# A change to a kernel

A Trainium2 kernel in raw Bass. Each change is traced through the code before it is run; then its result is given, and at the end why.

## The inputs

From the reference program:

~~~python
D_MODEL = 1024
BATCH = 1
SEQ = 512
DEPTH = 1
DEC_BATCH = 1
DEC_SEQ = 32
PAST_LEN = 128
CHUNK = 64
QBLOCK = 128
H_D = 4
DK_D = 64
DV_D = 128
H_R = 4
DK_R = 128
DV_R = 128
MIX_WIDTH = H_D * DV_D + H_R * DV_R
IN_COLS = 2 * H_D * 2 * DK_D + H_D * DV_D + 2 * H_R * DK_R + 2 * H_R * DV_R
N_MEM = 256
H_X = 4
HD_X = D_MODEL // H_X
PEER_HEADS = 8
N_KEYS = 128
N_EXPERTS = N_KEYS * N_KEYS
PEER_TOPK = 16
D_KEY = 256
PEER_BLOCK = 256
EPS = 1e-6
kernel_name = 'hybrid_diffattn_retnet_peer_stream_step'
_drawn_inputs = setup_inputs
def setup_inputs(seed: int = 0) -> dict:
    key = jax.random.key(seed)
    ks = jax.random.split(key, 32)
    nrm = lambda k, shape, s: jax.random.normal(k, shape, jnp.float32) * s
    gain = lambda k, shape: 1.0 + 0.01 * jax.random.normal(k, shape, jnp.float32)
    return {
        'x_prompt': nrm(ks[0], (BATCH, SEQ, D_MODEL), 1.0),
        'x_sample': nrm(ks[1], (DEC_BATCH, DEC_SEQ, D_MODEL), 1.0),
        'mem_prompt': nrm(ks[2], (BATCH, N_MEM, D_MODEL), 1.0),
        'cache_da_k': nrm(ks[3], (DEPTH, DEC_BATCH, PAST_LEN, H_D, 2, DK_D), 1.0),
        'cache_da_v': nrm(ks[4], (DEPTH, DEC_BATCH, PAST_LEN, H_D, DV_D), 1.0),
        'state_ret': nrm(ks[5], (DEPTH, DEC_BATCH, H_R, DK_R, DV_R), 1.0),
        'cache_mem_k': nrm(ks[6], (DEPTH, DEC_BATCH, N_MEM, H_X, HD_X), 1.0),
        'cache_mem_v': nrm(ks[7], (DEPTH, DEC_BATCH, N_MEM, H_X, HD_X), 1.0),
        'g_mix': gain(ks[8], (DEPTH, D_MODEL)),
        'w_in': nrm(ks[9], (DEPTH, D_MODEL, IN_COLS), D_MODEL ** -0.5),
        'lam_q1': nrm(ks[10], (DEPTH, DK_D), 0.1),
        'lam_k1': nrm(ks[11], (DEPTH, DK_D), 0.1),
        'lam_q2': nrm(ks[12], (DEPTH, DK_D), 0.1),
        'lam_k2': nrm(ks[13], (DEPTH, DK_D), 0.1),
        'g_da': gain(ks[14], (DEPTH, H_D, DV_D)),
        'g_ret': gain(ks[15], (DEPTH, H_R, DV_R)),
        'w_out': nrm(ks[16], (DEPTH, MIX_WIDTH, D_MODEL), MIX_WIDTH ** -0.5),
        'g_cross': gain(ks[17], (DEPTH, D_MODEL)),
        'g_mem': gain(ks[18], (DEPTH, D_MODEL)),
        'w_xq': nrm(ks[19], (DEPTH, D_MODEL, D_MODEL), D_MODEL ** -0.5),
        'w_xk': nrm(ks[20], (DEPTH, D_MODEL, D_MODEL), D_MODEL ** -0.5),
        'w_xv': nrm(ks[21], (DEPTH, D_MODEL, D_MODEL), D_MODEL ** -0.5),
        'w_xo': nrm(ks[22], (DEPTH, D_MODEL, D_MODEL), D_MODEL ** -0.5),
        'g_ffn': gain(ks[23], (DEPTH, D_MODEL)),
        'w_pq': nrm(ks[24], (DEPTH, D_MODEL, PEER_HEADS * D_KEY), D_MODEL ** -0.5),
        'peer_k1': nrm(ks[25], (DEPTH, PEER_HEADS, N_KEYS, D_KEY // 2), (D_KEY // 2) ** -0.5),
        'peer_k2': nrm(ks[26], (DEPTH, PEER_HEADS, N_KEYS, D_KEY // 2), (D_KEY // 2) ** -0.5),
        'peer_u': nrm(ks[27], (DEPTH, N_EXPERTS, D_MODEL), D_MODEL ** -0.5),
        'peer_v': nrm(ks[28], (DEPTH, N_EXPERTS, D_MODEL), PEER_HEADS ** -0.5),
        'g_final': gain(ks[29], (D_MODEL,)),
    }
def setup_inputs(seed=0):
    import zlib
    import numpy as np
    out = dict(_drawn_inputs(seed))
    spreads = {}
    factors = {'g_mix': 2.877,
     'lam_q1': 5.719,
     'g_da': 19.953,
     'g_ret': 5.601,
     'g_cross': 8.0,
     'g_mem': 5.785,
     'g_ffn': 29.264,
     'g_final': 34.167,
     'cache_da_k': 7.273,
     'cache_da_v': 8.0}
    for name, (base, spread) in spreads.items():
        noise = np.random.default_rng([zlib.crc32(name.encode()), seed]).standard_normal(out[name].shape)
        drawn = base * np.exp(spread * noise) if base else spread * noise
        out[name] = __import__('jax').numpy.asarray(drawn.astype(out[name].dtype))
    for name, factor in factors.items():
        out[name] = (out[name] * factor).astype(out[name].dtype)
    return out
~~~

## The kernel

This version passes the check below. Parts that the changes do not touch are left out, as marked.

~~~python
from contextlib import ExitStack
import numpy as np
import concourse.bass as bass
from concourse import mybir
ALU = mybir.AluOpType
ACT = mybir.ActivationFunctionType
AX_X = mybir.AxisListType.X
F32 = mybir.dt.float32
F32R = mybir.dt.float32r
BF16 = mybir.dt.bfloat16
U32 = mybir.dt.uint32
P = 128
D = 1024
C = D // P
# ... lines 15 to 21 left out
PAST = 128
CHUNK = 64
MEM = 256
PH = 8
KEYS = 128
TOPK = 16
EPS = 1e-6
LAM_INIT = 0.8 - 0.6
NEG = -1e30
FLOOR = -3.0e38
SLOPE8, G_DA, G_RET, GAMMA_L, GAMMA_LS, TAIL, TAIL_S = range(7)
NPAR = 8
QD, KD, VD, QR, KR, VR, GR = range(7)
NB_IN = 7
MK, MV, XQ = 0, 2, 4
NB_X = 6
SLOTS = 7
(U_MK0, U_QR, U_KR, U_MK1, U_VR, U_VRT, U_GR, U_MV, U_KT, U_QD, U_KD, U_VD, U_VDT,
 TURN) = 0, 1, 3, 5, 6, 8, 10, 12, 14, 16, 18, 20, 22, 24
U_FIRST = 8
def block_number(i, b):
    return i * 7 + {QD: 0, KD: 1, VD: 2, KR: 3, QR: 4, VR: 5, GR: 6}[b]
HALF_SLOT = {QD: 0, KD: 1, VD: 0, KR: 1, QR: 0, VR: 0, GR: 1}
N_WO = 7 * HEADS
N_XQ = N_WO + C
N_XO = N_XQ + 2 * HEADS
FRONT = N_XO + C
S_QR, S_MK0, S_KR, S_MK1, S_VR, S_GR, S_MV0 = range(7)
S_MV1, S_QD, S_KD, S_VD = range(4)
RAW_SLOT = {QD: S_QD, KD: S_KD, VD: S_VD, QR: S_QR, KR: S_KR, VR: S_VR, GR: S_GR}
XO_SLOT = [4, 5, 2, 3, 0, 1, 2, 3]
XO_TURN = [HEADS + 5, HEADS + 5] + [2 * HEADS + 3] * 4 + [2 * HEADS + 4] * 2
PQ_TURN = [2 * HEADS + 4, 2 * HEADS + 4, 2 * HEADS + 5, 2 * HEADS + 5]
GROUP = 4
TOK8 = 8
CTOK = GROUP * TOK8
ND = TP
NG = T - ND
NCHUNK = ND // CTOK
U1_GROUPS = 1
EXP_AFTER = (1, 7, 13, 20)
LOW_EVERY = 4.6
ZEROS = 64
ZROW = TP * KEYS * KEYS // (ZEROS * P)
ZW = 256
# ... lines 67 to 72 stand in the diff
PER_TURN = 4
FIRST_TURN = 3
class Plan:
    def __init__(self, nc, start):
        self.nc, self.end, self.start_of = nc, start, {}
    def place(self, name, shape, dt=F32):
        at = -(-self.end // 32) * 32
        self.start_of[name] = at
        self.end = at + (2 if dt == BF16 else 4) * int(np.prod(shape[1:]))
        return self.nc.alloc_sbuf_tensor_at(name, shape, dt, offset=at)
class Steps:
    def __init__(self, eng, sem):
        self.eng, self.sem, self.here = eng, sem, 0
    def restart(self):
        self.eng.sem_clear(self.sem)
        self.here = 0
    def link(self, ins):
        ins.then_inc(self.sem, 1)
        self.here += 1
        self.eng.wait_ge(self.sem, self.here)
def encoder_step(nc, d):
    with ExitStack() as whole:
        def sem(name):
            return whole.enter_context(nc.semaphore(name))
        plan = Plan(nc, nc.sbuf_base)
        xT = plan.place("xT", [P, C, T])
        sq = plan.place("sq", [P, 2, T])
        sq_sum = plan.place("sq_sum", [P, T])
        rms = plan.place("rms", [P, T])
        ident = plan.place("ident", [P, P])
        ones = plan.place("ones", [P, P])
        eps = plan.place("eps", [P, 2])
        gains = plan.place("gains", [P, 5, C])
        par = plan.place("par", [P, HEADS, NPAR])
        iota = plan.place("iota", [P, P])
        table = plan.place("table", [P, 1])[:]
        lam_in = plan.place("lam_in", [P, 4, DK])
        lam = plan.place("lam", [P, 4])
        wring = plan.place("wring", [P, SLOTS, C, P])
        bank = [whole.enter_context(nc.psum_tensor(f"bank{b}", [P, 512], F32)) for b in range(8)]
        x_landed = [sem(f"x_landed{p}") for p in range(4)]
        const_landed = sem("const_landed")
        w_landed = [sem(f"w_landed{s}") for s in range(SLOTS)]
        sq_ready, sq_used, rms_ready = sem("sq_ready"), sem("sq_used"), sem("rms_ready")
        sums_ready = sem("sums_ready")
        h_ready = sem("h_ready")
        vec, passed = sem("vec_steps"), sem("waits_passed")
        lam_ready = sem("lam_ready")
        out_stored = sem("out_stored")
        in_done, in_taken = sem("in_done"), sem("in_taken")
        cache_landed = sem("cache_landed")
        s_ready, s_taken, max_ready, e_ready = sem("s_ready"), sem("s_taken"), sem("max_ready"), sem("e_ready")
        a_ready, at_ready, at_taken, pv_ready, pv_taken = (
            sem("a_ready"), sem("at_ready"), sem("at_taken"), sem("pv_ready"), sem("pv_taken"))
        par_ready = sem("par_ready")
        dsq_ready, dss_ready, drms_ready, mixed_ready = (
            sem("dsq_ready"), sem("dss_ready"), sem("drms_ready"), sem("mixed_ready"))
        inner_ready, im_ready = sem("inner_ready"), sem("im_ready")
        u_ready, st_ready, ro_ready, ro_copied, mean_ready, oc_ready = (
            sem("u_ready"), sem("st_ready"), sem("ro_ready"), sem("ro_copied"), sem("mean_ready"),
            sem("oc_ready"))
        kd_stored, vd_stored, st_stored = sem("kd_stored"), sem("vd_stored"), sem("st_stored")
        wo_done, wo_taken = sem("wo_done"), sem("wo_taken")
        xo_done, xo_taken = sem("xo_done"), sem("xo_taken")
        mem_landed = sem("mem_landed")
        x_done, x_taken = sem("x_done"), sem("x_taken")
        mk_landed, cmk_landed, mv_landed, cmv_landed = (
            sem("mk_landed"), sem("cmk_landed"), sem("mv_landed"), sem("cmv_landed"))
        xq_ready = sem("xq_ready")
        xs_ready, xmax_ready, xe_ready, xp_ready, xt_ready, xt_taken, xpv_ready, xpv_taken = (
            sem("xs_ready"), sem("xmax_ready"), sem("xe_ready"), sem("xp_ready"), sem("xt_ready"),
            sem("xt_taken"), sem("xpv_ready"), sem("xpv_taken"))
        mk_stored, mv_stored = sem("mk_stored"), sem("mv_stored")
        unit_done, unit_taken = sem("unit_done"), sem("unit_taken")
        hi_ready, lo_ready = sem("hi_ready"), sem("lo_ready")
        hc_ready, hhi_ready = sem("hc_ready"), sem("hhi_ready")
        pk_landed = [sem("pk_landed0"), sem("pk_landed1")]
        sc_ready, sc_taken = sem("sc_ready"), sem("sc_taken")
        dif_ready, gexp_ready, head_ready = sem("dif_ready"), sem("gexp_ready"), sem("head_ready")
# ... lines 152 to 157 stand in the diff
        ag_landed = [sem("ag_landed0"), sem("ag_landed1")]
        w_ready, y_ready, y_taken = sem("w_ready"), sem("y_ready"), sem("y_taken")
        low_ready = sem("low_ready")
        diag_ready, spread_ready, xg_ready = sem("diag_ready"), sem("spread_ready"), sem("xg_ready")
        samp_ready, shuf_landed, sact_landed = sem("samp_ready"), sem("shuf_landed"), sem("sact_landed")
        row_landed = [sem(f"row_landed{p}") for p in range(RING)]
        row_used, acc_ready = sem("row_used"), sem("acc_ready")
        ys_ready, xs_added, sqs_ready, sums_s_ready, rms_s_ready = (
            sem("ys_ready"), sem("xs_added"), sem("sqs_ready"), sem("sums_s_ready"), sem("rms_s_ready"))
        halves = Plan(nc, plan.end)
        hs = [halves.place(n, [P, C, T], F32R) for n in ("h_hi", "h_lo")]
        us01 = [halves.place(n, [P, 2, C, P], F32R) for n in ("u_hi", "u_lo")]
        front = Plan(nc, halves.end)
        def fr(name, shape, dt=F32):
            return front.place(name, shape, dt)
        dist = fr("dist", [P, TP])
        dist_s = fr("dist_s", [P, PAST + TS])
        decay = fr("decay", [P, HEADS, P])
        cross_scale = fr("cross_scale", [P, HEADS, P])
        mixedT = fr("mixedT", [P, C, T])
        memT = fr("memT", [P, C, MEM])
        memn = fr("memn", [P, C, MEM])
        hp = fr("hp", [P, NPAR])
        qdT, kdT, qrT, krT, grT = (fr(n, [P, T]) for n in ("qdT", "kdT", "qrT", "krT", "grT"))
        vd, vr, kn = (fr(n, [P, NT, P]) for n in ("vd", "vr", "kn"))
        ck, cv, st_in = fr("ck", [P, PAST]), fr("cv", [P, P]), fr("st_in", [P, P])
        S = fr("S", [P, 2, 2, TP])
        mx, nmx, rs, ri = (fr(n, [P, 2, 2]) for n in ("mx", "nmx", "rs", "ri"))
        aT = fr("aT", [P, TP])
        od = fr("od", [P, T])
        sqo = fr("sqo", [P, T])
        rmo = fr("rmo", [P, T])
        qs = fr("qs", [P, T])
        im = fr("im", [P, TP + TS])
        st = fr("st", [P, NT, P])
        ro = fr("ro", [P, T])
        mkT, mv = fr("mkT", [P, 2, MEM]), fr("mv", [P, 2, MEM])
        cmk, cmv = fr("cmk", [P, 2, MEM]), fr("cmv", [P, 2, MEM])
        xqT = fr("xqT", [P, 2, T])
        E = fr("E", [P, 2, MEM])
        eT = fr("eT", [P, MEM])
        xm, xn, xr = (fr(n, [P, 2]) for n in ("xm", "xn", "xr"))
        vT = xqT[:, 0]
        assert front.end <= ZEROS_AT
        zeros = Plan(nc, ZEROS_AT).place("zeros", [P, ZW])
        first = Plan(nc, halves.end)
        us23 = [first.place(n, [P, 2, C, P], F32R) for n in ("u_hi_2", "u_lo_2")]
        us = [[us01[k][:, q] for q in range(2)] + [us23[k][:, q] for q in range(2)] for k in range(2)]
        late_at = first.end
        spare = Plan(nc, plan.start_of["wring"] + 4 * 4 * C * P)
# ... lines 208 to 254 left out
        vrow = after_hs.place("vrow", [P, RING, D])
# ... lines 256 to 259 left out
        w_hi = late.place("w_hi", [P, RING, ND], F32R)
        w_lo = late.place("w_lo", [P, RING, ND], F32R)
# ... lines 262 to 276 left out
        def half(h):
            return slice(h * HT, (h + 1) * HT)
        def tile_cols(t):
            return slice(TILES[t][0], TILES[t][0] + TILES[t][1])
# ... lines 281 to 301 left out
        def _(sp):
# ... lines 303 to 311 left out
            def weights(slot, src):
                sp.dma_start(wring[:, slot], src).then_inc(w_landed[slot], 16)
            def turn_weights(h, b, slot):
                weights(slot, d["w_in"][h, b])
            for b, slot in ((QD, S_QD), (KD, S_KD), (VD, S_VD)):
                turn_weights(0, b, slot)
# ... lines 318 to 465 left out
            def load_keys(slot, src):
                sp.dma_start(pk[:, slot], src).then_inc(pk_landed[slot], 16)
# ... lines 468 to 474 left out
            with sp.Fori(0, PH // 2 - 1) as i:
                for j in range(2):
                    for s in range(2):
                        b = 2 * j + s
                        sp.wait_ge(lo_ready, i * 4 + (FRONT + b + 1))
# ... lines 480 to 484 left out
            for b in range(4):
                sp.wait_ge(lo_ready, FRONT + NPQ - 4 + b + 1)
                weights(b, d["u"][0, b])
            def made_low(g, j, pooled):
                if pooled:
                    sp.wait_ge(lo_ready, g * GROUP + (FRONT + NPQ + j + 1))
                else:
                    sp.wait_ge(low_ready, g * GROUP + (j + 1 - POOL_TILES))
            def first_group(g, table, nxt, pooled):
                for j in range(GROUP):
# ... lines 495 to 497 left out
                    sp.wait_ge(unit_taken, (g * GROUP + j) * 2 + (4 + 2 * NPQ + 2))
# ... lines 499 to 514 left out
            def second_tiles(g, nxt):
                for j in range(GROUP):
                    sp.wait_ge(low_ready, g * GROUP + (KEYS + j + 1 - POOL_TILES))
# ... lines 518 to 536 left out
        def _(pool):
            def low(n, slot, dst, hi):
                pool.wait_ge(hi_ready, n + 1)
                pool.tensor_tensor(dst, wring[:, slot], hi.bitcast(F32), ALU.subtract).then_inc(lo_ready, 1)
            def low_block(n, raw, slot):
                low(n, raw, us[1][slot], us[0][slot])
            def low_odd(before):
                for c in range(1, C, 2):
                    pool.wait_ge(hhi_ready, C * before + c + 1)
                    pool.tensor_tensor(hs[1][:, c], mixedT[:, c], hs[0][:, c].bitcast(F32),
                                       ALU.subtract).then_inc(odd_ready, 1)
            def low_mixed(first, chunks):
                for k, c in enumerate(chunks):
                    pool.wait_ge(mixed_high, first + k + 1)
                    pool.tensor_tensor(hs[1][:, c], mixedT[:, c], hs[0][:, c].bitcast(F32),
                                       ALU.subtract).then_inc(mixed_low, 1)
# ... lines 553 to 579 left out
            for j in range(4):
                low_block(FRONT + j, j, j % 2)
                if j == 0:
                    low_odd(2)
            with pool.Fori(0, NPQ // 4 - 1) as i:
                for j in range(4):
                    low_block(i * 4 + (FRONT + 4 + j), j, j % 2)
# ... lines 587 to 602 left out
            with pool.Fori(0, U1_GROUPS) as i:
                for j in range(GROUP):
                    low_block(i * GROUP + (FRONT + NPQ + j), j, j)
# ... lines 606 to 608 left out
            for k in range(KG):
                to, src = slice(NG * k, NG * k + NG), slice(STEPS * k, STEPS * k + STEPS)
# ... lines 611 to 614 left out
            def gather_row(j):
                pool.indirect_dma_start(
                    out=vrow[:, j % RING], out_offset=None,
                    in_=d["v"].rearrange("g j k c n -> (g j k) (c n)"),
                    in_offset=bass.IndirectOffsetOnAxis(ap=eidx[:, j:j + 1], axis=0),
                ).then_inc(row_landed[j % RING], 16)
            pool.wait_ge(unit_done, 4 + 2 * (NPQ + KEYS))
            for j in range(RING):
# ... lines 623 to 631 left out
            for j in range(RING, STEPS):
                pool.wait_ge(row_used, j - RING + 1)
                gather_row(j)
        @block.tensor
        def _(pe):
# ... lines 637 to 658 left out
            def halves_ready(n):
                pe.wait_ge(hi_ready, n + 1)
                pe.wait_ge(lo_ready, n + 1)
            def product(out, slot, c, h, first, last):
                return passes(out, us[0][slot][:, c], us[1][slot][:, c], hs[0][:, c, half(h)],
                              hs[1][:, c, half(h)], first, last)
            def as_normed(outs, slot, k, before, done):
                for c in range(C):
                    chunk_normed(k, before, c)
                    for h in range(2):
                        m = product(outs[h][:, 0:HT], slot, c, h, c == 0, c == C - 1)
# ... lines 670 to 686 left out
            def memory_keys(i, u, slot):
                pe.wait_ge(w_landed[slot], i * 32 + 32)
                pe.wait_ge(in_taken, room(i, u))
                for c in range(C):
                    m = pe.matmul(bank[u % 2][:, 0:MEM], wring[:, slot, c], memn[:, c], start=c == 0, stop=c == C - 1)
                m.then_inc(in_done, 1)
            def memory_values(i, b, slot, turn):
                pe.wait_ge(w_landed[slot], turn)
                pe.wait_ge(in_taken, room(i, U_MV + b))
                for mt in range(2):
                    for c in range(C):
                        m = pe.matmul(bank[b][:, mt * P:(mt + 1) * P], memn[:, c, mt * P:(mt + 1) * P],
                                      wring[:, slot, c], start=c == 0, stop=c == C - 1)
                m.then_inc(in_done, 1)
            def scores(i, t):
# ... lines 702 to 706 left out
                for m_ in range(2):
                    ps = slice(DK * m_, DK * m_ + DK)
# ... lines 709 to 828 left out
            def output_unit(n, taken, done, b, slot, h, chunks, last_ready):
                halves_ready(b + n)
                pe.wait_ge(taken, b * 2 + (h + 1))
                for c in chunks:
                    if c in last_ready:
                        pe.wait_ge(last_low, last_ready[c])
                    m = product(bank[h][:, 0:HT], slot, c, h, c == 0, c == C - 1)
                if C - 1 in chunks:
                    m.then_inc(done, 1)
            def output_projection(n, taken, done, begun, last_ready):
# ... lines 839 to 842 left out
                with pe.Fori(0, C // 2 - 1) as i:
                    for slot in range(2):
                        for h in range(2):
                            output_unit(n, taken, done, i * 2 + (2 + slot), slot, h, range(C), {})
# ... lines 847 to 937 left out
            def unit(n, j, h, slot):
                pe.wait_ge(unit_taken, n * 2 + (h + 1))
                out = bank[(2 * j + h) % 4][:, 0:HT]
                for c in range(C):
                    m = product(out, slot, c, h, c == 0, c == C - 1)
                m.then_inc(unit_done, 1)
            with pe.Fori(0, PH // 2) as i:
                for j in range(2):
                    for s in range(2):
                        if j == 0 and s == 0:
                            pe.wait_ge(unit_taken, i * 8 + 2)
                            halves_ready(i * 4 + FRONT)
                            as_normed(bank[0:2], 0, NORM_FFN, 2, unit_done)
                        else:
                            halves_ready(i * 4 + (FRONT + 2 * j + s))
# ... lines 953 to 963 left out
            def first_products(g, j, pooled):
                pe.wait_ge(hi_ready, g * GROUP + (FRONT + NPQ + j + 1))
                if pooled:
                    pe.wait_ge(lo_ready, g * GROUP + (FRONT + NPQ + j + 1))
                else:
                    pe.wait_ge(low_ready, g * GROUP + (j + 1 - POOL_TILES))
                for h in range(2):
                    unit(g * GROUP + (NPQ + j), j, h, j)
# ... lines 972 to 978 left out
            def weighed(b, s, first, last):
                return passes(bank[b][:, 0:ND], us[0][s][:, b], us[1][s][:, b], w_hi[:, s], w_lo[:, s], first, last)
            def second_ready(x):
                pe.wait_ge(low_ready, x + (KEYS + 1 - POOL_TILES))
# ... lines 983 to 989 left out
            for b in (4, 5, 6, 7, 0, 1, 2, 3):
                if b == 0:
                    pe.wait_ge(unit_taken, 4 + 2 * (NPQ + KEYS))
# ... lines 993 to 1026 left out
        def _(act):
# ... lines 1028 to 1040 left out
            def split_high(slot, landed, dst_slot):
                act.wait_ge(w_landed[slot], landed)
                act.activation(us[0][dst_slot], wring[:, slot], ACT.Copy).then_inc(hi_ready, 1)
# ... lines 1044 to 1048 left out
            def high_halves(k):
                for c in range(C):
                    act.wait_ge(hc_ready, C * k + c + 1)
                    act.activation(hs[0][:, c], mixedT[:, c], ACT.Copy).then_inc(hhi_ready, 1)
            def high_mixed(c):
                act.activation(hs[0][:, c], mixedT[:, c], ACT.Copy).then_inc(mixed_high, 1)
# ... lines 1055 to 1080 left out
            def unit(n, dst, src, fn=ACT.Copy, scale=1.0):
                act.wait_ge(in_done, n)
                act.activation(dst, src, fn, scale=scale).then_inc(in_taken, 1)
            def unit_T(n, dst, fn=ACT.Copy, scale=1.0, first=0):
# ... lines 1085 to 1089 left out
            def mixer_turn(i, last):
# ... lines 1091 to 1099 left out
                def turned(t):
                    rows = TILES[t][1]
                    act.wait_ge(at_ready, i * NT + (t + 1))
                    if t < 4:
                        a = act.activation(aT[:, 0:(t + 1) * P], bank[4][:, 0:(t + 1) * P], ACT.Copy)
                    else:
                        act.activation(aT[:, 0:rows], bank[4][:, 0:rows], ACT.Copy)
                        a = act.activation(aT[0:TS, P:P + rows], bank[4][0:TS, P:P + rows], ACT.Copy)
# ... lines 1108 to 1151 left out
                act.activation(kn[:, 0:4].rearrange("p t n -> p (t n)"), bank[0][:], ACT.Copy,
                               scale=hp[:, TAIL:TAIL + 1])
                act.activation(kn[0:TS, 4], bank[1][0:TS, 0:P], ACT.Copy,
# ... lines 1155 to 1168 left out
                act.activation(ro[:, 0:TP], bank[2][:], ACT.Copy)
                act.activation(ro[:, TP:T], bank[3][:, 0:TS], ACT.Copy).then_inc(ro_copied, 1)
# ... lines 1171 to 1213 left out
            def query_unit(turn, k):
                b, h = k // 2, k % 2
                act.wait_ge(x_done, turn * 4 + (k + 1))
                act.activation(xq_next[b][:, half(h)], bank[h][:, 0:HT], ACT.Copy).then_inc(x_taken, 1)
            def block_after(turn, b):
                split_high(XQ + b, turn * 16 + 16 * (HEADS + 2), b)
            def cross_head(i, last):
# ... lines 1221 to 1226 left out
                def xturned(t):
                    rows = TILES[t][1]
                    act.wait_ge(xt_ready, i * NT + (t + 1))
                    act.activation(eT[:].rearrange("p (k n) -> p k n", k=2)[:, :, 0:rows],
                                   bank[4][:, 0:2 * P].rearrange("p (k n) -> p k n", k=2)[:, :, 0:rows],
                                   ACT.Copy).then_inc(xt_taken, 1)
# ... lines 1233 to 1246 left out
                        xexp(t + 2)
                        next_queries(t + 1)
                    if t % 2 and not last:
                        block_after(i + 1, t // 2)
            for k in range(4):
                query_unit(0, k)
                if k % 2:
                    block_after(0, k // 2)
            with act.Fori(0, HEADS - 1) as i:
                cross_head(i, False)
            cross_head(HEADS - 1, True)
            act.wait_ge(xpv_taken, 2 + HEADS * NT)
            for c in CROSS_LAST:
                high_mixed(c)
            blocks = [(XO_SLOT[b], 16 * XO_TURN[b]) for b in range(2, C)]
            output_highs(NORM_FFN, xo_taken, xo_done, blocks + [(0, 16 * PQ_TURN[0]), None])
            def high(free, slot, landed, dst):
                act.wait_ge(w_landed[slot], landed)
                act.wait_ge(unit_done, free)
                act.activation(dst, wring[:, slot], ACT.Copy).then_inc(hi_ready, 1)
            high_halves(2)
            with act.Fori(0, PH // 2) as i:
                for j in range(2):
                    for s in range(2):
                        b = 2 * j + s
                        high(i * 8 + (2 * b + 4), (b + 1) % 4, i * 16 + 16 * (PQ_TURN[(b + 1) % 4] + (b == 3)), us[0][(b + 1) % 2])
                        for h in range(2):
                            act.wait_ge(unit_done, i * 8 + (4 + 2 * b + h + 1))
                            act.activation(qpT[:, s, half(h)], bank[(2 * b + h) % 4][:, 0:HT],
                                           ACT.Copy).then_inc(unit_taken, 1)
                    act.wait_ge(sc_ready, i * 2 + (j + 1))
                    mine = sc[:, bass.ds(i * 2 + j, 1)].rearrange("p h s t n -> p (h s) t n")
                    for s in range(2):
                        act.activation(mine[:, s, 0:4].rearrange("p t n -> p (t n)"), bank[4 + s][:], ACT.Copy)
                    act.activation(mine[0:TS, :, 4], bank[6][0:TS, 0:2 * P].rearrange("p (s n) -> p s n", s=2),
                                   ACT.Copy).then_inc(sc_taken, 1)
            def next_high(g, j):
                s = (j + RING - 1) % RING
                high(g * 8 + 2 * (NPQ + j + RING - 1) - 2, s,
                     g * 16 + 16 * (PQ_TURN[s] + NPQ // 4 + (j + RING - 1) // RING), us[0][s])
            for n in range(1, RING - 1):
                high(4 + 2 * NPQ, n, 16 * (PQ_TURN[n] + NPQ // 4), us[0][n])
            def gelu(g, j):
                for h in range(2):
                    act.wait_ge(unit_done, (g * GROUP + (NPQ + j)) * 2 + (4 + h + 1))
                    if h == 0:
# ... lines 1293 to 1300 stand in the diff
                mine = gexp[:, 2 * pair:2 * pair + 2].rearrange("p h t k -> p (h t k)")
                act.activation(mine, mine, ACT.Exp).then_inc(gexp_ready, 1)
# ... lines 1303 to 1309 stand in the diff
                gate_exp(pair)
                g = end
            groups(g, KEYS // GROUP - 1 - g)
            def w_high(x, s, p):
# ... lines 1314 to 1320 stand in the diff
            w_high(1, 1, 1)
            activations(g, 3)
            with act.Fori(0, KEYS // GROUP - 1) as i:
                for j in range(GROUP):
                    next_high(i + KEYS // GROUP, j)
                    w_high(i * GROUP + (j + 2), (j + 2) % RING, j % 2)
            next_high(2 * KEYS // GROUP - 1, 0)
            for j in range(2):
                w_high(KEYS - 2 + j, 2 + j, j)
            act.activation(table, eps[:, 0:1], ACT.Sqrt)
            for c in range(C):
                act.wait_ge(y_taken, c + 1)
                squares(C * NORM_FINAL + c, xT[:, c, 0:ND], ND, c % 2)
            act.wait_ge(xs_added, 1)
            act.activation(sq_s[:], xT[:, :, ND:T], ACT.Square).then_inc(sqs_ready, 1)
            act.wait_ge(h_ready, C * NORM_FINAL)
            act.wait_ge(sums_ready, NORM_FINAL + 1)
            act.activation(rms4[:], bank[6][:, 0:TP // P], ACT.Sqrt, scale=1.0 / D, bias=eps[:, 0:1]).then_inc(rms_ready, 1)
            for c in range(C):
                a = act.activation(xg[:, c], xT[:, c, ND:T], ACT.Copy, scale=gains[:, NORM_FINAL, c:c + 1])
            a.then_inc(xg_ready, 1)
            act.wait_ge(sums_s_ready, 1)
            act.activation(rms[:, ND:T], bank[1][:, 0:NG], ACT.Sqrt, scale=1.0 / D,
                           bias=eps[:, 0:1]).then_inc(rms_s_ready, 1)
        @block.vector
        def _(dve):
            step = Steps(dve, vec)
            def add_squares(chunk, n, parity):
                dve.wait_ge(sq_ready, chunk + 1)
                dve.tensor_tensor(sq_sum[:, 0:n], sq_sum[:, 0:n], sq[:, parity, 0:n], ALU.add).then_inc(sq_used, 1)
                dve.wait_ge(sq_used, chunk + 3)
            def no_squares():
                step.link(dve.memset(sq_sum[:], 0))
            def normed(k, src, dst, n):
                dve.wait_ge(rms_ready, k + 1)
                step.link(dve.reciprocal(rms[:, 0:n], rms[:, 0:n]))
                for c in range(C):
                    dve.scalar_tensor_tensor(out=dst[:, c], in0=src[:, c], scalar=gains[:, k, c:c + 1],
                                             in1=rms[:, 0:n], op0=ALU.mult, op1=ALU.mult).then_inc(h_ready, 1)
                if k != NORM_FINAL:
                    no_squares()
            def normed_halves(k, before):
                dve.wait_ge(rms_ready, k + 1)
                step.link(dve.reciprocal(rms[:], rms[:]))
                def low_half(c):
                    dve.wait_ge(hhi_ready, C * before + c + 1)
                    dve.tensor_tensor(hs[1][:, c], mixedT[:, c], hs[0][:, c].bitcast(F32),
                                      ALU.subtract).then_inc(h_ready, 2)
# ... lines 1369 to 1375 left out
            def low_last(c, high):
                dve.wait_ge(mixed_high, high)
                dve.tensor_tensor(hs[1][:, c], mixedT[:, c], hs[0][:, c].bitcast(F32),
                                  ALU.subtract).then_inc(last_low, 1)
# ... lines 1380 to 1395 left out
            step.link(dve.tensor_tensor(lam[:, 0:1], lam[:, 3:4], lam[:, 2:3], ALU.subtract))
# ... lines 1397 to 1507 left out
                    dve.tensor_scalar(xn[0:rows, t % 2:t % 2 + 1], xm[0:rows, t % 2:t % 2 + 1],
                                      -(D // HEADS) ** -0.5, None, ALU.mult).then_inc(xmax_ready, 1)
                def xnorm(t):
                    rows = TILES[t][1]
                    dve.wait_ge(xe_ready, i * NT + (t + 2))
                    r = xr[0:rows, t % 2:t % 2 + 1]
                    step.link(dve.reciprocal(r, r))
                    dve.tensor_scalar(E[0:rows, t % 2], E[0:rows, t % 2], r, None, ALU.mult).then_inc(xp_ready, 1)
                def xoutput(t):
                    rows = TILES[t][1]
                    dve.wait_ge(xpv_ready, i * NT + (t + 1))
                    dve.tensor_scalar(mixedT[:, bass.ds(i * 2, 2), tile_cols(t)],
                                      bank[5 + t % 2][:, 0:2 * P].rearrange("p (b n) -> p b n", b=2)[:, :, 0:rows],
                                      1.0, None, ALU.mult).then_inc(xpv_taken, 1)
                xmax(0)
                xmax(1)
                for t in range(NT):
                    xnorm(t)
                    if t + 2 < NT:
                        xmax(t + 2)
                    if t >= 1:
                        xoutput(t - 1)
                if not last:
                    queries(i + 1)
                xoutput(NT - 1)
            with dve.Fori(0, HEADS - 1) as i:
                cross_head(i, False)
            cross_head(HEADS - 1, True)
            for k, c in enumerate(CROSS_LAST):
                low_last(c, C + len(CROSS_EARLY) + k + 1)
            residual(NORM_FFN, xo_done, xo_taken)
            results_stored(dve)
            step.restart()
            normed_halves(NORM_FFN, 2)
            for x in (v16, i16, c16, p16):
                a = step.link(dve.memset(x[:], 0))
            def top16(vals, idx, src, spare):
                step.link(dve.max(vals[:, 0:8], src))
                step.link(dve.max_index(idx[:, 0:8], vals[:, 0:8], src))
                step.link(dve.match_replace(spare, vals[:, 0:8], src, FLOOR))
                step.link(dve.max(vals[:, 8:16], spare))
                step.link(dve.max_index(idx[:, 8:16], vals[:, 8:16], spare))
            step.link(dve.tensor_tensor_reduce(out=scr[:, 0:P], in0=ident[:], in1=iota[:], scale=1.0, scalar=0.0,
                                               op0=ALU.mult, op1=ALU.add, accum_out=number[:]))
            for t in range(NT):
                step.link(dve.tensor_scalar(tokf[:, t:t + 1], number[:], float(t * P), None, ALU.add))
# ... lines 1554 to 1565 stand in the diff
                dve.tensor_scalar(scores_now[:, :, 0:4], sc[:, p, :, 0:4], 1.0, None, ALU.mult)
                step.link(dve.tensor_scalar(scores_now[0:TS, :, 4], sc[0:TS, p, :, 4], 1.0, None, ALU.mult))
                for s in range(2):
                    for t in range(NT):
                        rows = TILES[t][1]
                        top16(v16[0:rows, s, t], i16[0:rows, s, t], scores_now[0:rows, s, t], scr[0:rows, 0:KEYS])
                        yield 1.8
                for t in range(NT):
                    rows = TILES[t][1]
                    step.link(dve.tensor_tensor(cand[0:rows],
                                                v16[0:rows, 0, t][:, :, None].to_broadcast([rows, TOPK, TOPK]),
                                                v16[0:rows, 1, t][:, None, :].to_broadcast([rows, TOPK, TOPK]),
                                                ALU.add))
                    top16(c16[0:rows, t], p16[0:rows, t], cand[0:rows].rearrange("p a b -> p (a b)"),
                          scr[0:rows, :])
                    yield 2.9
                of_p = p16[:].rearrange("p t k -> p (t k)")
                dve.tensor_scalar(rank[:, 0], of_p, 4, None, ALU.logical_shift_right)
                dve.tensor_tensor(gexp[:, p], c16[:], c16[:, :, 0:1].to_broadcast([P, NT, TOPK]), ALU.subtract)
                dve.tensor_copy(keyf[:], i16[:])
                step.link(dve.tensor_scalar(rank[:, 1], of_p, TOPK - 1, None, ALU.bitwise_and))
                step.link(dve.tensor_copy(rankf[:], rank[:]))
                yield 1.2
                for s in range(2):
                    step.link(dve.tensor_tensor(hit[:], rankf[:, s][:, :, None].to_broadcast([P, NT * TOPK, TOPK]),
                                                iota[:, 0:TOPK][:, None, :].to_broadcast([P, NT * TOPK, TOPK]),
                                                ALU.is_equal))
                    h4 = hit[:].rearrange("p (t k) a -> p t k a", t=NT)
                    step.link(dve.tensor_tensor(h4, h4, keyf[:, s][:, :, None, :].to_broadcast([P, NT, TOPK, TOPK]),
                                                ALU.mult))
                    step.link(dve.tensor_reduce(picks[:, s], hit[:], AX_X, ALU.add))
                    yield 4.6
                step.link(dve.scalar_tensor_tensor(out=cell[:, p].rearrange("p t k -> p (t k)"), in0=picks[:, 0],
                                                   scalar=float(KEYS), in1=picks[:, 1], op0=ALU.mult, op1=ALU.add))
                step.link(dve.scalar_tensor_tensor(out=at[:], in0=cell[:, p], scalar=float(ND),
                                                   in1=tokf[:][:, :, None].to_broadcast([P, NT, TOPK]),
                                                   op0=ALU.mult, op1=ALU.add))
                step.link(dve.tensor_copy(gidx[:, p], at[:]))
                yield 0.8
            def gates_of(pair):
                dve.wait_ge(gexp_ready, pair + 1)
                mine = slice(2 * pair, 2 * pair + 2)
                step.link(dve.tensor_reduce(gsum[:], gexp[:, mine], AX_X, ALU.add))
                step.link(dve.reciprocal(gsum[:], gsum[:]))
                step.link(dve.tensor_tensor(gate[:, mine].rearrange("p h t k -> p (h t) k"),
# ... lines 1611 to 1616 left out
                        step.link(dve.tensor_copy(total[:, p], gate[:, p, 0:NT - 1]))
                    else:
                        shape = [P, TOPK, p, TOPK]
                        pairs = same[:, 0:TOPK * p * TOPK].rearrange("p (s h k) -> p s h k", s=TOPK, h=p)
                        for t in range(NT - 1):
                            step.link(dve.tensor_tensor(pairs, cell[:, p, t][:, :, None, None].to_broadcast(shape),
                                                        cell[:, 0:p, t][:, None].to_broadcast(shape), ALU.is_equal))
                            step.link(dve.tensor_tensor(pairs, pairs, gate[:, 0:p, t][:, None].to_broadcast(shape),
                                                        ALU.mult))
                            step.link(dve.tensor_reduce(more[:, t], pairs.rearrange("p s h k -> p s (h k)"), AX_X,
                                                        ALU.add))
                            yield 3 * (0.27 * p + 0.1)
                        step.link(dve.tensor_tensor(total[:, p], gate[:, p, 0:NT - 1], more[:], ALU.add))
                    dve.sem_inc(head_ready, 1)
            def finished(pair):
                for cost in gates_of(pair):
                    work(cost)
            waiting = None
            for p in range(PH):
                step.restart()
                for cost in top_head(p):
                    if p >= 2:
                        work(cost)
                    if waiting is not None and lows >= GROUP * EXP_AFTER[waiting] + 2:
                        finished(waiting)
                        waiting = None
                if p % 2:
                    assert waiting is None and lows <= GROUP * EXP_AFTER[p // 2] + 3
                    dve.sem_inc(dif_ready, 1)
                    waiting = p // 2
            step.restart()
            step.link(dve.tensor_copy(es[0:NG], cell[0:NG, :, NT - 1]))
            ef_s = es[0:NG].rearrange("p h k -> p (h k)")
            step.link(dve.tensor_copy(eu[0:NG], ef_s))
            step.link(dve.tensor_scalar(ef_s, ef_s, float(T), float(ND), ALU.mult, ALU.add))
            step.link(dve.tensor_scalar(ef_s, ef_s, number[0:NG], None, ALU.add))
            step.link(dve.tensor_copy(au[0:NG], ef_s))
            dve.tensor_reduce(fold[:], ident[:].rearrange("p (k t) -> p t k", t=NG), AX_X, ALU.add)
            while lows < GROUP * EXP_AFTER[waiting] + 2:
                work(LOW_EVERY)
            finished(waiting)
            step.link(dve.tensor_copy(gk_of[0:NG].rearrange("p (h k) -> p h k", h=PH), gate[0:NG, :, NT - 1]))
            dve.sem_inc(samp_ready, 1)
            while lows % GROUP:
                work(LOW_EVERY)
# ... lines 1662 to 1668 stand in the diff
                dve.tensor_tensor(wf[:, j % 2], aring[p][:, j], gring[p][:, j], ALU.mult).then_inc(wf_ready, 1)
                low(i * (2 * GROUP) + (KEYS + p * GROUP + j), j)
                dve.wait_ge(whi_ready, i * (2 * GROUP) + (p * GROUP + j + 1))
                dve.tensor_tensor(w_lo[:, j], wf[:, j % 2], w_hi[:, j].bitcast(F32), ALU.subtract).then_inc(w_ready, 1)
            def turn_of_weights(i, row=None):
                for p in range(2):
                    for j in range(GROUP):
                        weights_of(i, p, j, i * 32 + 32)
                        if row is not None and j % 2:
                            row(2 * p + j // 2)
            def add_row(turn, q):
                dve.wait_ge(row_landed[q], turn * 16 + 16)
                step.link(dve.scalar_tensor_tensor(out=acc[:], in0=vrow[:, q], scalar=wcol[:, q:q + 1], in1=acc[:],
                                                   op0=ALU.mult, op1=ALU.add))
                dve.sem_inc(row_used, 1)
            turns = KEYS // GROUP // 2
            with dve.Fori(0, FIRST_TURN) as i:
                turn_of_weights(i)
            dve.wait_ge(sact_landed, 16 * STEPS)
            step.restart()
            step.link(dve.memset(acc[:], 0))
            step.link(dve.tensor_tensor(ws[:], gk[:], sact[:], ALU.mult))
            with dve.Fori(0, STEPS // PER_TURN) as i:
                step.restart()
                step.link(dve.tensor_copy(wcol[:], ws[:, bass.ds(i * PER_TURN, PER_TURN)]))
                turn_of_weights(i + FIRST_TURN, lambda q, i=i: add_row(i, q))
            dve.sem_inc(acc_ready, 1)
            with dve.Fori(0, turns - FIRST_TURN - STEPS // PER_TURN) as i:
                turn_of_weights(i + (FIRST_TURN + STEPS // PER_TURN))
            for b in range(C):
                dve.wait_ge(y_ready, b + 1)
                dve.tensor_tensor(xT[:, b, 0:ND], bank[b][:, 0:ND], xT[:, b, 0:ND], ALU.add).then_inc(y_taken, 1)
                if b:
                    add_squares(C * NORM_FINAL + b - 1, ND, (b - 1) % 2)
            add_squares(C * NORM_FINAL + C - 1, ND, (C - 1) % 2)
            dve.wait_ge(ys_ready, 1)
            dve.tensor_tensor(xT[:, :, ND:T], bank[0][:, 0:C * NG].rearrange("p (c t) -> p c t", c=C),
                              xT[:, :, ND:T], ALU.add).then_inc(xs_added, 1)
            dve.wait_ge(rms_ready, NORM_FINAL + 1)
            step.link(dve.reciprocal(rms4[:], rms4[:]))
            for t in range(TP // P):
                dve.tensor_scalar(diag[:, t], ident[:], rms4[:, t:t + 1], None, ALU.mult).then_inc(diag_ready, 1)
            dve.wait_ge(rms_s_ready, 1)
            step.link(dve.reciprocal(rms[:, ND:T], rms[:, ND:T]))
            dve.wait_ge(xg_ready, 1)
            step.link(dve.tensor_tensor(yT[:, :, ND:T], xg[:], rms[:, ND:T][:, None, :].to_broadcast([P, C, NG]), ALU.mult))
# ... lines 1715 to 1800 left out
~~~

## The check

Each version is built for the chip and then run in the instruction-level simulator with its race detector on. The run must end, and the outputs must be finite and agree with the reference within bounds. A version can fail by a data race, a semaphore race, a deadlock, NaN or inf, wrong values, a read of memory that it has not written, or a refusal by the build. The simulator fills memory that was never written with NaN and refuses most reads of bytes that still belong to an earlier tile.

## Change 1, to the kernel above

~~~diff
--- before.py
+++ after.py
@@ -67,6 +67,7 @@
 ZEROS_AT = (229368 - 4 * ZW) // 32 * 32
 NPQ = 2 * PH
 RING = 4
+BANKED = GROUP + RING - 1
 POOL_TILES = U1_GROUPS * GROUP
 KG = P // NG
 STEPS = P // KG
@@ -152,6 +153,7 @@
         zero_ready, zero_landed = sem("zero_ready"), sem("zero_landed")
         scattered = [sem(f"scattered{t}") for t in range(NT - 1)]
         act_stored = [sem(f"act_stored{j}") for j in range(GROUP)]
+        banked = sem("banked")
         gate_ready, odd_ready = sem("gate_ready"), sem("odd_ready")
         mixed_high, mixed_low, last_low = sem("mixed_high"), sem("mixed_low"), sem("last_low")
         wf_ready, whi_ready = sem("wf_ready"), sem("whi_ready")
@@ -1293,8 +1295,17 @@
                         act.wait_ge(act_stored[j], (g + 1) * 16)
                     act.activation(actb[:, j, half(h)], bank[(2 * j + h) % 4][:, 0:HT],
                                    ACT.Gelu).then_inc(unit_taken, 1)
-            def activations(g, j):
+            def high_to_banks(g, j):
+                b, slot = 4 + 2 * ((j + RING - 1) % 2), (j + RING - 1) % RING
+                act.wait_ge(low_ready, g * GROUP + (j + RING - 2 - POOL_TILES))
+                for h in range(2):
+                    a = act.activation(bank[b + h][:], us[0][slot].bitcast(F32)[:, h * C // 2:(h + 1) * C // 2].rearrange(
+                        "p c n -> p (c n)"), ACT.Copy)
+                a.then_inc(banked, 1)
+            def activations(g, j, banks=False):
                 next_high(g, j)
+                if banks:
+                    high_to_banks(g, j)
                 gelu(g, j)
             def gate_exp(pair):
                 act.wait_ge(dif_ready, pair + 1)
@@ -1303,7 +1314,7 @@
             def groups(g, n):
                 with act.Fori(0, n) as i:
                     for j in range(GROUP):
-                        activations(i + g, j)
+                        activations(i + g, j, g > 0)
             g = 0
             for pair, end in enumerate(EXP_AFTER):
                 groups(g, end - g)
@@ -1314,7 +1325,7 @@
                 act.wait_ge(wf_ready, x + 1)
                 act.activation(w_hi[:, s], wf[:, p], ACT.Copy).then_inc(whi_ready, 1)
             g = KEYS // GROUP - 1
-            activations(g, 0)
+            activations(g, 0, True)
             activations(g, 1)
             w_high(0, 0, 0)
             activations(g, 2)
@@ -1554,12 +1565,19 @@
             def low(n, s):
                 dve.wait_ge(hi_ready, n + (FRONT + NPQ + 1))
                 dve.tensor_tensor(us[1][s], wring[:, s], us[0][s].bitcast(F32), ALU.subtract).then_inc(low_ready, 1)
+            def low_of_u(n, s):
+                dve.wait_ge(banked, n - (BANKED - 1))
+                for h in range(2):
+                    part = slice(h * C // 2, (h + 1) * C // 2)
+                    a = dve.tensor_tensor(us[1][s][:, part], wring[:, s, part],
+                                          bank[4 + 2 * (s % 2) + h][:].rearrange("p (c n) -> p c n", n=P), ALU.subtract)
+                a.then_inc(low_ready, 1)
             lows, spent = POOL_TILES, 0.0
             def work(cost):
                 nonlocal lows, spent
                 spent += cost
                 while spent >= LOW_EVERY:
-                    low(lows, lows % RING)
+                    (low_of_u if lows >= BANKED else low)(lows, lows % RING)
                     lows, spent = lows + 1, spent - LOW_EVERY
             def top_head(p):
                 dve.wait_ge(sc_taken, p + 2)
@@ -1662,7 +1680,7 @@
             late_low = lows
             with dve.Fori(0, (KEYS - late_low) // GROUP) as i:
                 for j in range(GROUP):
-                    low(i * GROUP + (late_low + j), j)
+                    low_of_u(i * GROUP + (late_low + j), j)
             def weights_of(i, p, j, turn):
                 if j == 0:
                     dve.wait_ge(ag_landed[p], turn)
~~~

### Trace

**1. Hunks in order.**
- Constants: `BANKED = GROUP + RING - 1` = 7.
- Semaphores: `banked` is added.
- ACT: `high_to_banks(g, j)` copies `us[0][slot]` into PSUM banks 4/5 or 6/7 and increments `banked`. `activations` gets the flag `banks`.
- ACT `groups`: the flag is `g > 0`.
- ACT tail: `activations(g, 0, True)` at g = 31.
- DVE: `low_of_u(n, s)` subtracts from the banks instead of `us[0]` and waits on `banked`, not `hi_ready`. `work` uses it from tile 7 on.
- DVE late loop: `low` becomes `low_of_u`.

**2. Which tiles are banked?** `next_high(g, j)` makes the high part of tile m = 4g + j + 3.
- `groups(0, 1)` passes False and makes tiles 3 to 6.
- `groups(1, 6)` starts at g = 1, j = 0, so m = 7.
- The last group call (g = 20, 11 trips) ends at g = 30, j = 3, so m = 126.
- `activations(31, 0, True)` makes m = 127, and j = 1..3 make 128..130 without banks.

Tiles 7..127 give 121 increments. On DVE, tile n waits for `n - (BANKED - 1)` = n - 6: tile 7 waits for 1, tile 60 for 54, tile 127 for 121. DVE tiles 4, 5, 6 still use `low`, and tiles from 128 on use `low` in `weights_of`. The counts match on both sides.

**3. Slots, banks and shapes.** ACT: slot (j+3)%4, b = 4 + 2*((j+3)%2). For m = 7, j = 0, slot 3, banks 6 and 7. DVE tile 7: s = 3, banks 4+2*1+h = 6, 7. For m = 8: slot 0, banks 4, 5 on both sides. The late loop uses slot j, with `late_low` a multiple of 4 after `while lows % GROUP`. `h * C // 2` gives 0 and 4, so each half is [128, 4, 128] = 512 fp32 = 2 KiB, one whole bank. DVE takes one SBUF and one PSUM input, and the ACT output is 4-byte. The Trainium skill's PSUM page limits VectorE to one PSUM tensor input, which holds here.

**4. Can ACT overwrite a bank that DVE still reads?** The wait is `low_ready >= 4g + j - 2`. Tile n's low makes the count n - 3, so this is tile 4g + j + 1 = m - 2, the previous user of the pair. For m = 9: g = 1, j = 2, count 4, tile 7. For m = 127: count 122, tile 125. `low_ready` is attached to the second DVE half, and DVE is FIFO. This reuse is ordered. ACT and DVE otherwise work on different pairs.

**5. Do other users of banks 4 to 7 meet this?** Score copies out of banks 4, 5, 6 are ACT's own and are issued long before, after `sc_ready`; unit outputs use `(2*j + h) % 4`, banks 0 to 3. The accumulation in banks 4 to 7 starts with v tile 0, whose `second_ready` is `low_ready >= 125`, tile 128's low, which follows tile 127's bank read on DVE. The lines around the first `weighed` are left out, as are those that last used bank 7. Nothing printed conflicts.

**6. Does the new ACT wait close a cycle?** At `gate_exp(pair)` ACT has banked tiles up to 4*end + 2 and needed only the low of 4*end. DVE waits for `gexp_ready` once lows >= 4*end + 2, so tiles up to 4*end + 1 are issued, all with available banks. Conversely, before `dif_ready` DVE has issued at most tile 4*end + 2 (`lows <= GROUP * EXP_AFTER[p // 2] + 3`). For end = 7 that is tile 30, banked at g = 6, j = 3. For end = 1 `lows` is still 4. In the tail, the bank copy of 127 waits for low 125, which needs only its own banked value. A low never waits for a gelu of the same or a later tile: the high of m needs units of tile m - 4, and `gelu` comes after. No cycle.

**7. `low_of_u` no longer waits for `hi_ready`: what went with it?** It reads `wring[:, s]`, landed before ACT's split, and writes `us[1][s]`, free because `high` waited for `unit_done` of tile m - 4. `banked` comes later on ACT than those waits, so DVE inherits both. In `low_of_u` DVE no longer reads `us[0]`. The replacement covers DVE.

**8. Who orders ACT's new read of `us[0]`?** The sequence for g = 1, j = 0 is:
- `act.wait_ge(w_landed[3], ...)`, `act.wait_ge(unit_done, ...)`;
- `act.activation(us[0][3], wring[:, 3], ACT.Copy).then_inc(hi_ready, 1)`;
- `act.wait_ge(low_ready, 2)`, since 4 + 0 - 2 = 2, tile 5's low;
- `act.activation(bank[6][:], us[0][3]...[:, 0:4])`.

The last line reads bytes that the instruction just before it on the same engine writes. Does `low_ready >= 2` imply that the write of tile 7 finished? No: tile 5's low depends on tile 5's high, an earlier increment. No wait on `hi_ready` for tile 7 (value FRONT + NPQ + 8) stands between the pair. Is queue order enough? ScalarE's queue is strict FIFO, but the Trainium skill's VectorE page reports a same-engine read after write without a semaphore read stale, including a ScalarE accumulator output used as the next operation's scale; it says that a semaphore removes it. The kernel guards such pairs elsewhere: `Steps.link` waits after each DVE write, and `w_lo` is reached through `whi_ready`.

**9. Does another wait rescue it on other trips?** Middle trip g = 10, j = 2, m = 45: `low_ready >= 40`, tile 43. Last, m = 127: tile 125. The required low is always two tiles older, so nothing orders the pair. The second half copy reads `us[0][slot][:, 4:8]`, the tail of the write; one operation intervenes, but no semaphore does.

**10. Weighing.** Counts, banks, reuse, operand rules and progress hold. The remaining fault is the unordered write and read of `us[0][slot]` on ACT, met first at tile 7 on every schedule, because no semaphore path exists. A race detector that works from semaphore order should report it before any output is compared. The doubt is whether the detector accepts adjacent ScalarE instructions in queue order. The forecast is a data race.

Verdict before the run: it fails with a data race (chance of passing: 22 in 100).

### Result

The version failed with a data race.

~~~text
RaceCondition: Single-core race (core 0)
READ(u_hi_2_110) without proper synchronization with prior op WRITE(u_hi_2_110) which is Activation instruction #484, but this READ is only synchronized with Activation instructions through #479.
Prior Instruction I-7239 : ACT Activation wait:S[unit_done]>=R[Activation_tmp_7236] out=[dt.float32r@u_hi_2_110_set+1024:[[2048, 128], [1, 1024]]] in=[dt.float32@wring_62_set+3072:[[7168, 128], [1, 1024]], 0, 1, 0] func=ActivationFunctionType.Copy  update:S[hi_ready]++1
Current Instruction I-7245 : ACT Activation wait:S[low_ready]>=R[Activation_tmp_7242] out=[dt.float32@bank6_set:[[512, 128], [1, 512]]] in=[dt.float32@u_hi_2_110_set+1024:[[2048, 128], [1, 512]], 0, 1, 0] func=ActivationFunctionType.Copy 
~~~

## Trying a fix

Step 8 found it: I-7239 is `high` for tile 7, writing `us[0][3]` (`u_hi_2_110`) as instruction #484; I-7245 is the first copy in `high_to_banks`, synchronized only through #479. A wait on that tile's own `hi_ready`, FRONT + NPQ + 8 here, must precede the copies.

~~~diff
--- before.py
+++ after.py
@@ -1298,4 +1298,5 @@
             def high_to_banks(g, j):
                 b, slot = 4 + 2 * ((j + RING - 1) % 2), (j + RING - 1) % RING
+                act.wait_ge(hi_ready, g * GROUP + (FRONT + NPQ + j + RING))
                 act.wait_ge(low_ready, g * GROUP + (j + RING - 2 - POOL_TILES))
                 for h in range(2):
~~~

Tile 4g + j + 3 raises `hi_ready` to 4g + FRONT + NPQ + j + 4, exactly the new count; `next_high` issues that increment just before, so no cycle arises. Rewriting `us[0][slot]` waits for `unit_done`, which follows `low_ready` and hence `banked`. The space totals do not change. What remains is a hidden conflict over banks 4 to 7 in left-out lines, which looks unlikely, so a pass is expected. Chance of passing: 87 in 100.

The patched version passed the check.

The pass confirms that the wait on the tile's own `hi_ready` closes the reported race, and that no further fault shows in this check; the patched version was not run on a chip. It cures the fault. It adds one wait on ACT before the copies; the banks, `low_of_u` and the flags stay. Only the forecast's remark on banks 4 to 7 leaned on left-out lines.

## Why change 1 failed

By the checker's rule, a same-engine read after write on ScalarE needs a semaphore path from the write to the read, or an explicit drain between them. Before the change, DVE's `low` read `us[0][s]` behind its own wait on `hi_ready`; `low_of_u` dropped that wait with the read, and ACT's new read got none.

On a chip the harm is unclear: the VectorE page's stale ScalarE case is an accumulator output used as the next `scale`.

The trace in hindsight. Step 8 decided it: it named the missing count, and the message and the patched version's pass bear it out. Step 9's values recount: m = 45 waits for 40, tile 43; m = 127 waits for 122, tile 125. The 121 increments of step 2 and the progress bounds of step 6 hold, but step 6 says too much at end = 1: `groups(0, 1)` passes False, so no tile is banked yet there. Step 8's remark that `Steps.link` waits after each DVE write is too wide: it adds a wait only after the instructions passed to it, and the copy into `keyf` is not one of them. The result settles step 10's doubt: the checker does not accept adjacent ScalarE instructions in queue order as ordering a read after a write. Step 5 rested partly on left-out lines around `weighed` and the last users of bank 7; the patched version's pass supports it in the simulator.

To carry over. When an added instruction reads a buffer that the same engine has just written, check that an explicit drain, or a wait on that write's increment or on an increment ordered after it, even through another engine, stands before the read; a wait on another engine's older progress, here two tiles back, does not order the pair.
